# A change to a kernel

A Trainium2 kernel in Tile. Each change is traced through the code before it is run; then its result is given, and at the end why.

## The inputs

From the reference program:

~~~python
D_MODEL = 1024
BATCH = 1
SEQ = 256
DEPTH = 2
GRID_W = 64
CTX_LEN = 256
MLA_HEADS = 8
QK_NOPE = 64
QK_ROPE = 32
V_HEAD = 64
Q_LORA = 384
KV_LORA = 256
ROPE_BASE = 10000.0
Q_BLOCK = 128
MLA_SCALE = (QK_NOPE + QK_ROPE) ** -0.5
MLSTM_HEADS = 4
MQK = 64
MV = 128
CHUNK = 64
FGATE_BIAS_LO = 3.0
FGATE_BIAS_HI = 6.0
N_GROUPS = 4
EXPERTS_PER_GROUP = 8
N_EXPERTS = N_GROUPS * EXPERTS_PER_GROUP
TOP_K_IN_GROUP = 2
D_EXPERT = 256
DEEPNORM_ALPHA = (2 * DEPTH) ** 0.25
DEEPNORM_BETA = (8 * DEPTH) ** -0.25
LN_EPS = 1e-6
IN_SIZES = (Q_LORA, KV_LORA + QK_ROPE, MLSTM_HEADS * MQK, MLSTM_HEADS * MQK,
            MLSTM_HEADS * MV, MLSTM_HEADS * MV, 4 * MLSTM_HEADS, 2 * D_MODEL)
D_IN = sum(IN_SIZES)
F32 = jnp.float32
kernel_name = 'hybrid_mla_mlstm_hmoe_dit'
_drawn_inputs = setup_inputs
def setup_inputs(seed: int = 0) -> dict:
    key = jax.random.key(seed)
    ks = iter(jax.random.split(key, 40))
    L, D = DEPTH, D_MODEL
    def nrm(shape, scale):
        return jax.random.normal(next(ks), shape, F32) * scale
    def gain(shape):
        return 1.0 + nrm(shape, 0.05)
    fg = jnp.linspace(FGATE_BIAS_LO, FGATE_BIAS_HI, MLSTM_HEADS, dtype=F32)
    b_gates = jnp.concatenate([nrm((L, MLSTM_HEADS), 0.1), fg + nrm((L, MLSTM_HEADS), 0.1),
                               nrm((L, MLSTM_HEADS), 0.1), fg + nrm((L, MLSTM_HEADS), 0.1)], axis=-1)
    return {
        'x': nrm((BATCH, SEQ, D), 1.0),
        'c': nrm((BATCH, D), 1.0),
        'ctx': nrm((BATCH, CTX_LEN, D), 1.0),
        'c_ctx': nrm((D,), 1.0),
        'w_ada': nrm((L, D, 6 * D), D ** -0.5),
        'b_ada': nrm((L, 6 * D), 0.1),
        'w_in': nrm((L, D, D_IN), D ** -0.5),
        'b_gates': b_gates,
        'w_uq': nrm((L, Q_LORA, MLA_HEADS * (QK_NOPE + QK_ROPE)), Q_LORA ** -0.5),
        'w_uk': nrm((L, KV_LORA, MLA_HEADS * QK_NOPE), KV_LORA ** -0.5),
        'w_uv': nrm((L, KV_LORA, MLA_HEADS * V_HEAD), KV_LORA ** -0.5),
        'g_qn': gain((L, Q_LORA)),
        'g_kvn': gain((L, KV_LORA)),
        'g_mh': gain((L, MLSTM_HEADS * MV)),
        'w_bo_mla': nrm((L, MLA_HEADS * V_HEAD, D), (MLA_HEADS * V_HEAD) ** -0.5 * DEEPNORM_BETA),
        'w_bo_mlstm': nrm((L, MLSTM_HEADS * MV, D), (MLSTM_HEADS * MV) ** -0.5 * DEEPNORM_BETA),
        'w_out': nrm((L, D, D), D ** -0.5 * DEEPNORM_BETA),
        'ln1_g': gain((L, D)),
        'ln1_b': nrm((L, D), 0.02),
        'w_rg': nrm((L, D, N_GROUPS), D ** -0.5),
        'b_rg': nrm((L, N_GROUPS), 0.01),
        'w_re': nrm((L, D, N_EXPERTS), D ** -0.5),
        'b_re': nrm((L, N_EXPERTS), 0.01),
        'w_e_gate': nrm((L, N_EXPERTS, D, D_EXPERT), D ** -0.5),
        'w_e_up': nrm((L, N_EXPERTS, D, D_EXPERT), D ** -0.5),
        'w_e_down': nrm((L, N_EXPERTS, D_EXPERT, D), D_EXPERT ** -0.5 * DEEPNORM_BETA),
        'ln2_g': gain((L, D)),
        'ln2_b': nrm((L, D), 0.02),
    }
def setup_inputs(seed=0):
    import zlib
    import numpy as np
    out = dict(_drawn_inputs(seed))
    spreads = {}
    factors = {'w_uq': 2.898,
     'w_uk': 3.654,
     'g_qn': 8.0,
     'g_kvn': 8.0,
     'g_mh': 7.329,
     'b_rg': 4.593,
     'b_re': 3.996}
    for name, (base, spread) in spreads.items():
        noise = np.random.default_rng([zlib.crc32(name.encode()), seed]).standard_normal(out[name].shape)
        drawn = base * np.exp(spread * noise) if base else spread * noise
        out[name] = __import__('jax').numpy.asarray(drawn.astype(out[name].dtype))
    for name, factor in factors.items():
        out[name] = (out[name] * factor).astype(out[name].dtype)
    return out
~~~

## The kernel

This version passes the check below. Parts that the changes do not touch are left out, as marked.

~~~python
import math
from contextlib import ExitStack
import numpy as np
import concourse.bass as bass
import concourse.tile as tile
from concourse import mybir
F32 = mybir.dt.float32
F32R = mybir.dt.float32r
BF16 = mybir.dt.bfloat16
I32 = mybir.dt.int32
AF = mybir.ActivationFunctionType
OP = mybir.AluOpType
AX = mybir.AxisListType
D = 1024
NCTX = 256
T = 512
NT = 4
L = 2
DIN = 4272
E = 32
EPS = 1e-6
ALPHA = (2 * L) ** 0.25
# ... lines 23 to 25 left out
NSTAT = 2048
# ... lines 27 to 62 left out
INS = ["x", "c", "ctx", "c_ctx", "w_ada", "b_ada", "w_in", "b_gates", "w_uq", "w_uk", "w_uv", "g_qn", "g_kvn",
# ... lines 64 to 71 left out
class Kern:
    NW = 4
    NU = 40
    NST = 12
    NPM = 4
    UW = 516
    def __init__(self, tc, I, out, dbg=None, stop=None):
        self.tc, self.nc, self.I, self.out = tc, tc.nc, I, out
# ... lines 80 to 86 left out
    def u(self, dt=F32, name="u"):
        return self.mp.tile([128, self.UW], dt, tag="u", name=name, bufs=self.NU)[:, 0:512]
    def st(self, dt=F32, name="st"):
        return self.cp.tile([128, 512], dt, tag="st", name=name, bufs=self.NST)
    def pm(self, dt=F32, name="pm"):
        return self.cp.tile([128, 512], dt, tag="pm", name=name, bufs=self.NPM)
    def sm(self, shape, name, dt=F32, bufs=3):
        return self.cur.tile(shape, dt, tag="sm_" + name, name=name, bufs=bufs)
    def ps(self, kind="g", dt=F32):
        return self.pp.tile([128, 512], dt, tag="ps_" + kind, name="ps_" + kind, bufs=self.PSB[kind])
    def w(self, name="w"):
        if self.half is None:
            t = self.wp.tile([128, 2048], F32, tag="W", name=name, bufs=self.NW)
# ... lines 100 to 110 left out
        return self.wp.tile([128, 2048], F32, tag="W", name=name, bufs=self.NW)
    def w2(self, name="w2"):
        return self.ep.tile([128, 2048], F32, tag="W2", name=name, bufs=self.NW2)
    def rsqrt(self, out, v, name):
        self.newton(out, v, self.sm(list(v.shape), name + "_ra"))
    def newton(self, out, v, a):
        nc = self.nc
        nc.vector.tensor_scalar(out.bitcast(I32), v.bitcast(I32), -0.5, GUESS, op0=OP.mult, op1=OP.add)
        for _ in range(3):
            if v.shape[1] == 1:
                nc.vector.tensor_scalar(a, out, v, out, op0=OP.mult, op1=OP.mult)
            else:
                nc.vector.tensor_tensor(out=a, in0=out, in1=out, op=OP.mult)
                nc.vector.tensor_tensor(out=a, in0=a, in1=v, op=OP.mult)
            nc.vector.scalar_tensor_tensor(out, a, -1.5, out, op0=OP.add, op1=OP.mult)
    def sub(self, out, a, b):
# ... lines 127 to 133 stand in the diff
        pn = src.shape[0]
        hi, lo = self.pair(n, name, weights)
        def view(t):
            v = t[0:pn]
            if len(src.shape) == 3:
# ... lines 139 to 145 stand in the diff
        if n <= 256:
            a = new(F32R, name)
            return a[:, 0:n], a[:, 256:256 + n]
        return [new(F32R, name + c)[:, 0:n] for c in "hl"]
    def split_ps(self, src, hi, lo):
        self.nc.scalar.activation(hi, src, AF.Copy)
        self.nc.vector.tensor_tensor(out=lo, in0=src, in1=hi.bitcast(F32), op=OP.subtract)
    def mm3(self, out, terms):
        n = len(terms)
        for i, (ah, al, bh, bl) in enumerate(terms):
            self.nc.tensor.matmul(out, lhsT=ah, rhs=bh, start=(i == 0), stop=False)
            self.nc.tensor.matmul(out, lhsT=ah, rhs=bl, start=False, stop=False)
            self.nc.tensor.matmul(out, lhsT=al, rhs=bh, start=False, stop=(i == n - 1))
    def ln_stats(self, xs, eps=EPS):
        nc = self.nc
        n = len(xs)
        mv, r, v, a = (self.ss_tile([128, 4 if nm == "mv" else 2], nm) for nm in ("mv", "r", "v", "a"))
        mv = mv.rearrange("p (t c) -> p t c", c=2)
        for i, x in enumerate(xs):
            st = self.ss_tile([128, 2, 6], "st")
            for h in range(2):
                nc.vector.bn_stats(st[:, h], x[:, h * 512:(h + 1) * 512])
            nc.vector.bn_aggr(mv[:, i], st)
        for i in range(n):
            c = slice(i, i + 1)
            nc.vector.tensor_scalar(v[:, c], mv[:, i, 1:2], eps, 0.5, op0=OP.add, op1=OP.mult)
            self.newton(r[:, c], v[:, c], a[:, c])
        return [(mv[:, i, 0:1], r[:, i:i + 1]) for i in range(n)]
    def ln_scale(self, x):
        (mean, r), = self.ln_stats([x])
        nb = self.ss_tile([128, 1], "nb")
        self.nc.vector.scalar_tensor_tensor(nb, mean, -1.0, r, op0=OP.mult, op1=OP.mult)
        return r, nb
    def ss_tile(self, shape, name):
        return self.cp.tile(shape, F32, tag="ln_" + name, name="ln_" + name, bufs=5)
    def affine(self, dst, src, mean, r, g, b, fast):
        nc = self.nc
        if not fast:
            nb = self.ss_tile([128, 1], "nb")
            nc.vector.scalar_tensor_tensor(nb, mean, -1.0, r, op0=OP.mult, op1=OP.mult)
        for h in range(2):
            d, x = dst[h], src[h]
            if fast:
                nc.vector.scalar_tensor_tensor(d, x, mean, g[h], op0=OP.subtract, op1=OP.mult)
                nc.vector.scalar_tensor_tensor(d, d, r, b[h], op0=OP.mult, op1=OP.add)
            else:
                nc.scalar.activation(d, x, AF.Identity, scale=r, bias=nb)
                nc.gpsimd.tensor_tensor(out=d, in0=d, in1=g[h], op=OP.mult)
                nc.vector.tensor_tensor(out=d, in0=d, in1=b[h], op=OP.add)
    def router_weights(self, l):
        nc, I = self.nc, self.I
        self.wr = wr = self.cp.tile([128, 8, 36], F32, tag="wr", name="wr", bufs=1)
        self.br = self.cp.tile([128, 36], F32, tag="br", name="br", bufs=1)
        for o, w, nm in ((0, 4, "rg"), (4, 32, "re")):
            for t, src in ((wr[:, :, o:o + w], I["w_" + nm][l].rearrange("(k p) n -> p k n", p=128)),
                           (self.br[:, o:o + w], I["b_" + nm][l].partition_broadcast(128))):
                self.tc.keep_in_program_order(nc.sync.dma_start(out=t, in_=src))
        self.lgt = self.cp.tile([128, NT, 36], F32, tag="lgt", name="lgt", bufs=1)
    def logits(self, ts, out):
        nc = self.nc
        for t in ts:
            hT = []
            for g in range(2):
                p = self.ps("ta"[t % 2])
# ... lines 210 to 212 left out
                nc.scalar.activation(hT[g], p, AF.Copy)
# ... lines 214 to 216 left out
    def rows_of(self, src, name, new):
        res = []
        for h in range(2):
            t = new(name=name)
            self.nc.sync.dma_start(out=t, in_=src[h * 512:(h + 1) * 512].partition_broadcast(128))
# ... lines 222 to 227 left out
    def run(self):
        tc, nc, I = self.tc, self.nc, self.I
        with ExitStack() as ctx:
            self.cp = ctx.enter_context(tc.tile_pool(name="const", bufs=1))
            self.wp = ctx.enter_context(tc.tile_pool(name="wslots", bufs=self.NW))
            self.dp = ctx.enter_context(tc.tile_pool(name="dram", bufs=1, space=bass.MemoryType.DRAM))
            self.cur = self.cp
            self.setup()
            for l in range(L):
                self.l = l
                self.PSB = {"g": 2, "a": 3, "t": 2, "d": 1}
                self.half, self.wi = None, -1
                self.NU = 34 if l == L - 1 else 40
                with tc.tile_pool(name=f"mix{l}", bufs=1, reuse_waits="tile") as self.mp, \
                        tc.tile_pool(name=f"psx{l}", bufs=1, space=bass.MemoryType.PSUM, reuse_waits="tile") as self.pp:
                    self.cur = self.mp
                    self.mixer(l)
                if self.stop == f"mix{l}":
                    return
                self.PSB = {"g": 1, "a": 2, "t": 2, "d": 3}
                self.NW2 = 9 if l == L - 1 else 7
                self.spare = [self.X01] if l == L - 1 else []
                with tc.tile_pool(name=f"moe{l}", bufs=1, reuse_waits="tile") as self.ep, \
                        tc.tile_pool(name=f"psm{l}", bufs=1, space=bass.MemoryType.PSUM, reuse_waits="tile") as self.pp:
                    self.cur = self.ep
                    self.moe(l)
                if self.stop == f"moe{l}":
                    return
    def setup(self):
        nc, I = self.nc, self.I
        cst = self.cst = self.cp.tile([128, N_CST - C_CAPF], F32, name="cst")
        self.X01 = self.cp.tile([128, 2 * D], F32, name="X01")
        self.X = [self.X01[:, t * D:(t + 1) * D] if t < 2 else self.cp.tile([128, D], F32, name=f"X{t}") for t in range(NT)]
        self.cr = self.cp.tile([128, 2, 8], F32, name="cr")
        nc.sync.dma_start(out=self.cr[:, 0], in_=I["c_ctx"].rearrange("(p k) -> p k", k=8))
        nc.sync.dma_start(out=self.cr[:, 1], in_=I["c"].rearrange("o (p k) -> p (o k)", k=8))
        for t in range(NT):
            src = I["ctx"] if t < 2 else I["x"]
            nc.scalar.dma_start(out=self.X[t], in_=src[0, (t % 2) * 128:(t % 2) * 128 + 128, :])
            if t == 0:
                self.ident = self.cp.tile([128, 128], F32, name="ident")
                nc.scalar.dma_start(out=self.ident, in_=I["cst"][:, C_ID:C_ID + 128])
        self.capf = cst[:, C_CAPF - C_CAPF:C_CAPF - C_CAPF + 128]
        self.capb = cst[:, C_CAPB - C_CAPF:C_CAPB - C_CAPF + 128]
        self.misc = cst[:, C_MISC - C_CAPF:C_MISC - C_CAPF + N_MISC]
        self.identr = self.cp.tile([64, 64], F32R, name="identr")
        nc.scalar.activation(self.identr, self.ident[0:64, 0:64], AF.Copy)
        self.sT = self.cp.tile([128, 8, 32], F32, name="sT")
        nc.gpsimd.memset(self.sT, 0.0)
        th = self.sm([128, 2, 8], "th")
        nc.scalar.activation(th, self.cr, AF.Tanh, scale=0.5)
        nc.vector.scalar_tensor_tensor(th, th, 1.0, self.cr, op0=OP.add, op1=OP.mult)
# ... lines 280 to 285 stand in the diff
        self.onesb = self.cp.tile([128, 128], BF16, name="onesb")
        nc.vector.memset(self.onesb, 1.0)
        self.zr = self.zeros[0:64].to_broadcast([64, 512])
        self.small = []
        for l in range(L):
            bg, gq, gk = (self.cp.tile([128, w], F32, name=f"{nm}{l}") for nm, w in (("bg", 16), ("gq", 3), ("gk", 2)))
            self.bcast(bg, I["b_gates"][l])
            nc.gpsimd.dma_start(out=gq, in_=I["g_qn"][l].rearrange("(k p) -> p k", p=128))
            nc.gpsimd.dma_start(out=gk, in_=I["g_kvn"][l].rearrange("(k p) -> p k", p=128))
            self.small.append((bg, gq, gk))
        self.ss = [self.cp.tile([128, 2, 2, 8], F32, name=f"ss{l}") for l in range(L)]
    def ada(self, l, g, late=False):
        nc, I = self.nc, self.I
        wv = I["w_ada"][l].rearrange("(p k) n -> k p n", k=8)
        ps = self.ps("d")
        def bias():
# ... lines 302 to 308 stand in the diff
        for kb in range(8):
            if late:
                t = self.wm("wada")
                wt = self.halves2(t)
            else:
                wt = [self.w("wada") for c in range(2)]
            for c in range(2):
                d = nc.sync.dma_start(out=wt[c], in_=wv[kb][:, g * 2048 + c * 1024:g * 2048 + c * 1024 + 1024])
                if late:
                    self.tc.keep_in_program_order(d)
            for c in range(4):
                nc.tensor.matmul(ps[32 * c:32 * c + 32], lhsT=self.sT[:, kb],
                                 rhs=wt[c // 2][:, (c % 2) * 512:(c % 2) * 512 + 512],
                                 start=(kb == 0), stop=(kb == 7))
            if kb < 7:
                yield
        bt = bias() if bt is None else bt
        nc.vector.tensor_tensor(out=bt, in0=ps, in1=bt, op=OP.add)
        if g == 0:
            self.ada_cols(l, bt)
        for r in range(2):
            dst = self.ada_d[l][r:r + 1, g * 2048:g * 2048 + 2048].rearrange("o (c n) -> (o c) n", c=4)
            (nc.gpsimd if l else nc.sync).dma_start(out=dst, in_=bt[r:128:32])
        yield
    def ada_cols(self, l, o):
        nc = self.nc
        p = self.ps("t")
# ... lines 336 to 342 left out
    def ada_row(self, l, r, w):
        return self.ada_d[l][r, w * D:(w + 1) * D]
    def bcast(self, dst, row):
        self.nc.gpsimd.dma_start(out=dst, in_=row.partition_broadcast(128))
# ... lines 347 to 351 left out
    def chain(*gs):
        for g in gs:
            yield from g
    @staticmethod
    def weave(main, steps, fills):
        done = [0.0] * len(fills)
        for i in range(steps):
            next(main, None)
            for j, (g, n) in enumerate(fills):
                want = n * (i + 1) / steps
                while done[j] < want:
                    done[j] += 1
                    next(g, None)
    def load_cols(self, src, c0, n, extra=None):
        nk = src.shape[0] // 128
        tot = n + (extra[1] if extra else 0)
        kt = 1024 // tot
        kt = 4 if kt >= 4 else kt
        sv = src.rearrange("(k p) n -> p k n", p=128)
        res = []
        for k in range(0, nk, kt):
            v = self.w("wc")[:, 0:kt * tot].rearrange("p (k n) -> p k n", k=kt)
            for o, c, m in [(0, c0, n)] + ([(n, *extra)] if extra else []):
# ... lines 375 to 381 stand in the diff
                v = v[:, :, cols]
            nk, n = v.shape[1:]
# ... lines 384 to 390 stand in the diff
        tc, nc, I = self.tc, self.nc, self.I
        last = l == L - 1
        QT = [2, 3] if last else [0, 1, 2, 3]
        nq = len(QT) * 128
        q0 = QT[0] * 128
        mp = self.mp
        win = I["w_in"][l]
# ... lines 398 to 403 stand in the diff
            next(ada0)
# ... lines 405 to 411 stand in the diff
            for g in range(2):
                xn = (self.u if l else self.st)(name="xn")
                nc.scalar.activation(xn, self.X[t][:, g * 512:g * 512 + 512], AF.Identity, scale=r, bias=nb)
                p = self.ps("t")
                for k in range(4):
                    nc.tensor.transpose(p[:, k * 128:(k + 1) * 128], xn[:, k * 128:(k + 1) * 128], self.ident)
                if l == 0:
                    xT[t, g] = self.u(name="xT")
                    nc.scalar.activation(xT[t, g], p, AF.Copy)
                    continue
                oh, ol = hh[:, 4 * g:4 * g + 4, ts], hl[:, 4 * g:4 * g + 4, ts]
                pv = p.rearrange("p (k c) -> p k c", k=4)
                h = self.pm(name="h").rearrange("p (k c) -> p k c", k=4)
                ss = self.ss[l]
                for k in range(4):
                    k8 = 4 * g + k
                    sc, sh = ss[:, t // 2, 1, k8:k8 + 1], ss[:, t // 2, 0, k8:k8 + 1]
                    if k < 2:
                        nc.scalar.activation(h[:, k], pv[:, k], AF.Identity, scale=sc, bias=sh)
                    else:
# ... lines 432 to 440 stand in the diff
            wkr = self.wsplit(vkr)
            ss = self.ss[l]
            for k in range(8):
                h = self.pm(name="h")
                c = slice(k % 4 * 128, k % 4 * 128 + 128)
                for t in range(NT):
                    s = slice(t * 128, t * 128 + 128)
                    sc, sh = ss[:, t // 2, 1, k:k + 1], ss[:, t // 2, 0, k:k + 1]
                    if t == 3:
                        nc.gpsimd.tensor_scalar(h[:, s], xT[t, k // 4][:, c], sc, sh, op0=OP.mult, op1=OP.add)
                    elif t == 1:
                        nc.scalar.activation(h[:, s], xT[t, k // 4][:, c], AF.Identity, scale=sc, bias=sh)
                    else:
                        nc.vector.tensor_scalar(h[:, s], xT[t, k // 4][:, c], sc, sh, op0=OP.mult, op1=OP.add)
# ... lines 455 to 480 stand in the diff
        GN = 2 * l
        for dst, c0, t0, n, sc in ((mk, 928, 0, T, 1.0), (mq, 672, q0, nq, 0.125)):
            v = self.load_cols(win, c0, 256)
            for b in range(2):
                p = cm(v, b, t0, n)
                a = self.u(name="mqk")
                nc.scalar.activation(a[:, 0:n], p[:, 0:n], AF.Copy, scale=sc)
# ... lines 488 to 504 stand in the diff
                v = self.load_cols(win, 1696 + c * 256, 256)
                for t, p in tm(v, QT):
                    for i in range(2):
                        nc.scalar.activation(tpo[2 * c + i][:, t], p[:, i * 128:i * 128 + 128], AF.Tanh, scale=0.5)
                    yield
        qd = {}
        def kd_cols():
            for t in QT:
                qd[t] = self.u(name="qd")
            v = self.load_cols(win, 256, 256)
            for t, p in tm(v, range(NT)):
                if t in QT:
                    nc.scalar.activation(qd[t][:, 256:384], p[:, 0:128], AF.Copy)
                nc.vector.tensor_copy(kd[t][:, 0:128], p[:, 128:256])
                yield
        def qd_cols():
            v = self.load_cols(win, 0, 256)
            for t, p in tm(v, QT):
                nc.scalar.activation(qd[t][:, 0:256], p[:, 0:256], AF.Copy)
                yield
        def gate_cols(i, tg):
            for b2 in range(4):
                va = self.load_cols(win, (2224, 3248)[i] + b2 * 256, 256)
                for b in range(2):
                    p = cm(va, b, q0, nq)
                    if not last:
# ... lines 531 to 534 left out
                    nc.scalar.activation(tg[2 * b2 + b], p[:, 0:nq], AF.Tanh, scale=0.5)
                    yield
        def gated(i, src, stash, ahead=None):
            tgs = {} if ahead is None else ahead
            cols = gate_cols(i, tgs) if ahead is None else None
            for b2 in range(4):
                vo = self.load_cols(I[("w_bo_mla", "w_bo_mlstm")[i]][l], b2 * 256, 256)
                for b in range(2):
                    if cols:
                        next(cols)
                        yield
                    tg = tgs[2 * b2 + b]
                    ws = self.wsplit(vo, slice(b * 128, b * 128 + 128))
                    p = self.ps("g")
                    self.mm3(p[:, 0:nq], [(ws[k][0], ws[k][1], src[k][0][:, 0:nq], src[k][1][:, 0:nq])
                                          for k in range(4)])
                    nc.vector.scalar_tensor_tensor(tg, tg, 1.0, p[:, 0:nq], op0=OP.add, op1=OP.mult)
                    stash(2 * b2 + b, tg)
                    yield
        yB, yh, yl = {}, {}, {}
        def fin(m, tg):
            nc.gpsimd.tensor_tensor(out=tg, in0=tg, in1=yB[m], op=OP.add)
            yh[m], yl[m] = self.split_sb(tg, "y")
            if l == 0:
# ... lines 559 to 565 stand in the diff
        A = self.mla_setup(l, QT, qd, kd, krg[:, :, 0:32])
        tgB = {} if last else None
        parts = {"p": po_cols, "k": kd_cols, "K": A["kvn"], "v": A["kv"], "q": qd_cols, "Q": A["qnn"], "n": A["qn"],
# ... lines 569 to 577 stand in the diff
        fill = gated(1, hmT, lambda m, tg: yB.__setitem__(m, tg), tgB)
        ada10 = self.ada(1, 0) if l == 0 else iter(())
        att = A["attend"](oT)
        next(att)
        run(mlstm)
        self.weave(att, 7, [(fill, 10 if last else 14), (ada10, NA)])
        run(att)
        run(fill)
# ... lines 586 to 588 left out
        def load_rows():
            rows["g"] = self.rows_of(I["ln1_g"][l], "lg", self.u)
            rows["b"] = self.rows_of(I["ln1_b"][l], "lb", self.u)
# ... lines 592 to 594 left out
        def out_cols():
            for c in range(4):
                v, = self.load_cols(I["w_out"][l][c * 256:(c + 1) * 256], 0, 512)
                wo[0].extend(self.split_sb(v[:, k], "wo") for k in range(2))
                yield
        fill = out_cols()
        for i, _ in enumerate(gated(0, oT, fin)):
            if i == LR:
                load_rows()
            if i % 2 and i > 8:
                next(fill, None)
        run(fill)
# ... lines 607 to 611 left out
        self.tab = {r: [self.rows_of(self.ada_row(l, r, w), "tab", self.st) for w in (4, 3)] for r in kinds}
        wh = mp.tile([128, 8, 512], F32R, tag="hT", name="woh", bufs=2)
        wl = mp.tile([128, 8, 512], F32R, tag="hT", name="wol", bufs=2)
        for c, v in enumerate(self.load_cols(I["w_out"][l], 512, 512)):
            for k in range(2):
                k8 = 2 * c + k
                nc.scalar.activation(wh[:, k8], v[:, k], AF.Copy)
                self.sub(wl[:, k8], v[:, k], wh[:, k8].bitcast(F32))
# ... lines 620 to 622 left out
        def project(t, h):
            hs = slice(h * 512, h * 512 + 512)
            s = slice((t - QT[0]) * 128, (t - QT[0]) * 128 + 128)
            X = self.X[t][:, hs]
            p = self.ps("g")
            self.mm3(p, [(yh[k][:, s], yl[k][:, s], wo[h][k][0], wo[h][k][1]) for k in range(8)])
            a = self.pm(name="yo")
            nc.vector.scalar_tensor_tensor(a, p, 0.5 / ALPHA, g1[t // 2][h], op0=OP.mult, op1=OP.mult)
            eng = nc.vector if t == QT[-1] and h else nc.gpsimd
            return eng.tensor_tensor(out=X, in0=X, in1=a, op=OP.add)
        def norms(ts):
            for t, (mean, r) in zip(ts, self.ln_stats([self.X[t] for t in ts], EPS / ALPHA ** 2)):
                X2 = self.halves(self.X[t])
                self.affine(X2, X2, mean, r, lg, lb, str(t) in F1)
            for t, (mean, r) in zip(ts, self.ln_stats([self.X[t] for t in ts])):
                tab = self.tab[t // 2]
                self.h2[t] = [self.st(name="h2") for _ in range(2)]
                self.affine(self.h2[t], self.halves(self.X[t]), mean, r, tab[0], tab[1], str(t) in F2)
# ... lines 641 to 643 left out
        for t in QT:
            for h in range(2):
                done = project(t, h)
                if t == 2 and not last and h == 0:
# ... lines 648 to 654 left out
        pl = self.ps("a")
        for i in range(0, len(QT), 2):
            self.logits(QT[i:i + 2], pl)
        nq_ = slice(QT[0], NT)
        nc.vector.tensor_tensor(out=self.lgt[:, nq_], in0=pl[:, 0:NT * 36].rearrange("p (t c) -> p t c", t=NT)[:, nq_],
                                in1=self.br[:, None, :].to_broadcast([128, len(QT), 36]), op=OP.add)
        if not last:
            run(ada10)
        for t in QT:
            self.dump(f"x1_{l}_{t}", self.X[t])
    def gates(self, l, pg):
        nc, I = self.nc, self.I
        sm = self.sm
        bg = self.small[l][0]
        gb = sm([128, NT, 16], "gb", bufs=1)
        nc.vector.tensor_tensor(out=gb, in0=pg, in1=bg[:, None, :].to_broadcast([128, NT, 16]), op=OP.add)
# ... lines 671 to 676 left out
        nc.scalar.activation(ab, ab, AF.Exp, scale=-1.0)
        nc.vector.tensor_scalar(z, ab, 2.0, None, op0=OP.add)
        nc.vector.reciprocal(z, z)
# ... lines 680 to 688 left out
        gv = ga.rearrange("p (t x d c) -> p t x d c", t=NT, x=2, d=2)
# ... lines 690 to 692 left out
        yield
        p = self.ps("t")
        for t in range(NT):
# ... lines 696 to 698 left out
        def unrev(dst, src, p0, s0, fn):
            for lo, hi in ((0, 256), (256, 512)):
                rv = slice(hi - 1, lo - 1 if lo else None, -1)
                fn(dst[p0:p0 + 32, lo:hi], src[s0:s0 + 32, rv])
# ... lines 703 to 731 left out
    def mlstm(self, l, QT, gates, mq, mk, V1, tpo, out):
        nc, I = self.nc, self.I
# ... lines 734 to 741 left out
        def weights(h):
            b, ro = h // 2, 64 * (h % 2)
            nb = []
# ... lines 745 to 752 left out
            for s in range(NT):
# ... lines 754 to 764 left out
                for d in range(2):
# ... lines 766 to 768 left out
                    def cols(a, e, o):
# ... lines 770 to 778 left out
                    for a, e in runs([t for t in reach if t != s]):
                        nc.scalar.activation(wt[:, cols(a, e, off)], nb[d][:, (a - q0) * 128:(e - q0) * 128], AF.Exp,
                                             bias=ucol)
# ... lines 782 to 791 left out
        def values(h):
            hm = self.u(name="hm").rearrange("p (t c) -> p t c", t=4)
            for t in QT:
# ... lines 795 to 808 left out
                st = self.sm([128, 6], "hst", bufs=4)
# ... lines 810 to 812 left out
        def finish(h, hm):
# ... lines 814 to 827 left out
            hi, lo = self.pair(nq, "hmT")
# ... lines 829 to 841 left out
    def mla_setup(self, l, QT, qd, kd, kr):
        nc, I = self.nc, self.I
# ... lines 844 to 846 left out
        sm = self.sm
        _, gq, gk = self.small[l]
        S = {}
# ... lines 850 to 872 left out
        def kv_part():
            vk, = self.load_cols(I["w_uk"][l], 0, 512)
            vv, = self.load_cols(I["w_uv"][l], 0, 512)
# ... lines 876 to 886 left out
            k2 = self.pm(name="k2")[:, 0:256].rearrange("p (t c) -> p t c", t=NT)
# ... lines 888 to 923 left out
        def query(h):
# ... lines 925 to 930 left out
            src = S["uq"][:, :, (h % 2) * 96:(h % 2) * 96 + 96]
# ... lines 932 to 943 left out
        def soft(h):
            for grp in ([0, 1], [2], [3]):
# ... lines 946 to 960 left out
                for i in range(ng):
                    nc.scalar.activation(P[:, i * nk:i * nk + nk], sv[:, i], AF.Exp, scale=SCALE,
                                         bias=mx[:, i:i + 1], accum_out=su[:, i:i + 1])
# ... lines 964 to 987 left out
        def mix(hp, res):
# ... lines 989 to 995 left out
            hi, lo = self.pair(nq, "o")
# ... lines 997 to 1015 left out
    def route(self, l, QT):
        nc, I, sm, misc = self.nc, self.I, self.sm, self.misc
# ... lines 1018 to 1100 left out
        nc, sm, misc, V = self.nc, self.sm, self.misc, self.nc.vector
# ... lines 1102 to 1121 left out
    def moe(self, l):
        tc, nc, I, sm, ep = self.tc, self.nc, self.I, self.sm, self.ep
        last = l == L - 1
        QT = [2, 3] if last else [0, 1, 2, 3]
# ... lines 1126 to 1136 left out
        def load(es):
            res = {}
            for c in range(2):
                for e in es:
                    wt = self.wm("we")
                    r0 = (l * E + e) * 128
# ... lines 1143 to 1148 left out
        def load_down(es, by_cols):
            res = {}
            wt = {e: self.wm("we") for e in es}
            for c in range(2):
                for e in es:
                    w = wt[e][:, c * 1024:c * 1024 + 1024]
                    r0 = (l * E + e) * 128
                    if by_cols:
                        src = we[2][r0:r0 + 128].rearrange("p (k n) -> p k n", k=2)[:, :, c * 512:c * 512 + 512]
                        nc.sync.dma_start(out=w.rearrange("p (k n) -> p k n", k=2), in_=src)
                    else:
                        nc.sync.dma_start(out=w, in_=we[2][r0:r0 + 128, c * 1024:(c + 1) * 1024])
# ... lines 1161 to 1164 left out
        def load_indexed(ob, new=None):
# ... lines 1166 to 1170 left out
            if new is None:
                for k in range(8):
                    wt = self.st(name="wx")
# ... lines 1174 to 1176 left out
                for c in range(2):
                    for h in range(2):
                        Wd[0, c, h] = self.st(name="wx")
# ... lines 1180 to 1198 left out
        xrs = [ep.tile([128, D], F32, tag=f"xr{i}", name="xr", bufs=1) for i in range(3)]
        for x in xrs:
            nc.gpsimd.memset(x, 0.0)
        xi = [0]
        def gather(tok, m, x=None):
            ti = sm([128, 1], "ti", I32)
            if x is None:
                x = xrs[xi[0] % 3]
                xi[0] += 1
# ... lines 1208 to 1212 left out
        def turn(x, m):
            xs = ep.tile([128, 8, 128], F32, tag="xs", name="xs", bufs=2)
            xv = x.rearrange("s (p k) -> s k p", k=8)
            for h in range(2):
                p = self.ps("t")
# ... lines 1218 to 1220 left out
                nc.scalar.activation(xs[:, 4 * h:4 * h + 4, 0:m], pv, AF.Copy)
# ... lines 1222 to 1228 left out
        def who(s0, sfx=""):
            o = []
            for nm, by in (("tk", lambda c: iot[:, 0:N]), ("ws", lambda c: rows[:, 2 + c, 0:N])):
                v = sm([128, 3], nm + sfx, bufs=1 if sfx else 4)
                for c in range(2):
                    b_ = self.pm(name="pb")
                    nc.vector.scalar_tensor_tensor(b_[:, 0:N], rows[:, c, 0:N], float(s0), by(c),
                                                   op0=OP.is_equal, op1=OP.mult, accum_out=v[:, c:c + 1])
# ... lines 1237 to 1239 left out
        def up(xs, W, ne, ws):
            m = 64 * ne
            p = self.ps("g")
# ... lines 1243 to 1248 left out
            nc.vector.scalar_tensor_tensor(si[0:m], si[0:m], ws[0:m], p[0:m, 256:512], op0=OP.mult, op1=OP.mult)
            return si
        def hidden(si, ne):
            m = 64 * ne
            t = self.ps("t")
# ... lines 1254 to 1256 left out
            nc.scalar.activation(hT_[:, :, 0:m], t[:, 0:256].rearrange("p (c s) -> p c s", c=2)[:, :, 0:m], AF.Copy)
            return hT_
        def down(hT_, W, ne):
            m = 64 * ne
            yh, yl = ([self.st(F32R, nm) for h in range(2)] for nm in ("yh", "yl"))
            for h in range(2):
                p = self.ps("a")
# ... lines 1264 to 1270 left out
        def combine(parts, sums=None):
            for i, t in enumerate(QT):
                for h in range(2):
                    hs = slice(h * 512, h * 512 + 512)
                    p = self.ps("d")
# ... lines 1276 to 1279 left out
                    a = self.pm(name="acc") if sums else ep.tile([128, 512], F32, tag="acc", name="acc", bufs=2)
                    nc.vector.tensor_tensor(out=a, in0=p, in1=g2[t // 2][h], op=OP.mult)
                    X = self.X[t][:, hs]
                    if sums:
                        nc.vector.scalar_tensor_tensor(X, a, 1.0, X, op0=OP.mult, op1=OP.add,
                                                       accum_out=sums[t][:, h:h + 1])
                    else:
                        nc.gpsimd.tensor_tensor(out=X, in0=X, in1=a, op=OP.add)
# ... lines 1288 to 1298 stand in the diff
            tok, ws = who(NSTAT + 64 * ob, "" if new else "x")
            xs = turn(gather(tok, 64, None if new else xrs[2]), 64)
            yh, yl = down(hidden(up(xs, W, 1, ws), 1), Wd, 1)
            self.drain(combine([(place(NSTAT + 64 * ob), yh, yl, 64)]))
        done = []
        hid = None
        comb = iter(())
        def finish(hid):
# ... lines 1307 to 1311 left out
        def fetch(j):
            tok, ws = who(128 * j)
            return ws, gather(tok, 128)
# ... lines 1315 to 1317 left out
        o0, om = (0, 8) if last else (1, 16)
# ... lines 1319 to 1325 left out
        with tc.manual_schedule(engines={eng.PE}):
            xs = turn(got[0][1], 128)
            for j in range(E // 2):
                W = load([2 * j, 2 * j + 1])
                ws, _ = got.pop(j)
                si = up(xs, W, 2, ws)
# ... lines 1332 to 1337 left out
                if len(done) == 2 or last and done and j == E // 2 - 1:
                    self.drain(comb)
                    comb = combine(done)
                    done = []
                for _ in range(n):
                    next(comb, None)
                hid = hidden(si, 2), j
                if j == 3:
                    self.drain(comb)
# ... lines 1347 to 1352 stand in the diff
        lg, lb = ln2[:, 0:D], ln2[:, D:2 * D]
        self.drain(comb)
        sums = {t: sm([128, 3], "sum", bufs=n) for t in QT}
        comb = combine(done, sums)
        for t in QT:
            for h in range(2):
                next(comb)
            X = self.X[t]
            nm, s2 = self.ss_tile([128, 4], "mv")[:, 0:1], sums[t][:, 2:3]
            nc.vector.tensor_scalar(nm, sums[t][:, 0:1], sums[t][:, 1:2], -1.0 / D, op0=OP.add, op1=OP.mult)
            r = stats(X, nm, EPS / ALPHA ** 2)
            nc.vector.scalar_tensor_tensor(X, X, nm, lg, op0=OP.add, op1=OP.mult)
            if last:
                for h in range(2):
                    hs = slice(h * 512, h * 512 + 512)
                    nc.vector.scalar_tensor_tensor(X[:, hs], X[:, hs], r, lb[:, hs], op0=OP.mult, op1=OP.add)
                    nc.sync.dma_start(out=self.out[0, (t - 2) * 128:(t - 1) * 128, hs], in_=X[:, hs])
                continue
            nc.vector.scalar_tensor_tensor(X, X, r, lb, op0=OP.mult, op1=OP.add, accum_out=s2)
            self.dump(f"x2_{l}_{t}", X)
            nm, nb = self.ss_tile([128, 4], "mv")[:, 0:1], self.ss_tile([128, 1], "nb")
            nc.vector.tensor_scalar(nm, s2, -1.0 / D, None, op0=OP.mult)
            r = stats(X, nm, EPS)
            nc.vector.tensor_tensor(out=nb, in0=nm, in1=r, op=OP.mult)
            self.nlx[t] = (r, nb)
        if not last:
            self.drain(self.ada(1, 1, True))
            self.half = None
def kernel(**inputs):
# ... lines 1382 to 1384 left out
    arrays, I = {}, {}
    allin = {n: np.ascontiguousarray(inputs[n]) for n in INS}
    allin["cst"] = const_table()
    for n, a in allin.items():
        arrays[f"in_{n}"] = a
        I[n] = nc.dram_tensor(f"in_{n}", a.shape, mybir.dt.from_np(a.dtype), kind="ExternalInput").ap()
    out = nc.dram_tensor("out_0", (1, 256, D), F32, kind="ExternalOutput").ap()
    with tile.TileContext(nc, schedule_with_timeline_sim=True) as tc:
        Kern(tc, I, out).run()
    r = _run(nc, [arrays], core_ids=[0])
    return r.results[0]["out_0"]
~~~

## The check

Each version is built for the chip and then run in the instruction-level simulator with its race detector on. The run must end, and the outputs must be finite and agree with the reference within bounds. A version can fail by a data race, a semaphore race, a deadlock, NaN or inf, wrong values, a read of memory that it has not written, or a refusal by the build. The simulator fills memory that was never written with NaN and refuses most reads of bytes that still belong to an earlier tile. Tile gives a tile its slot at its first write; tiles of one tag take their slots in the order in which the code first writes them, while other ready work may be reordered; a deadlock over slots is found when the kernel is built.

## Change 1, to the kernel above

~~~diff
--- before.py
+++ after.py
@@ -127,7 +127,7 @@
         self.rr += 1
         eng = self.nc.gpsimd if self.rr % 3 == 0 else self.nc.vector
         eng.tensor_tensor(out=out, in0=a, in1=b, op=OP.subtract)
-    def split_sb(self, src, name="s", weights=False):
+    def split_sb(self, src, name="s", weights=False, pool=False):
         n = 1
         for s in src.shape[1:]:
             n *= s
@@ -139,7 +139,10 @@
                 v = v.rearrange("p (a b) -> p a b", a=src.shape[1])
             return v
         self.nc.scalar.activation(view(hi), src, AF.Copy)
-        self.sub(view(lo), src, view(hi).bitcast(F32))
+        if pool:
+            self.nc.gpsimd.tensor_tensor(out=view(lo), in0=src, in1=view(hi).bitcast(F32), op=OP.subtract)
+        else:
+            self.sub(view(lo), src, view(hi).bitcast(F32))
         return view(hi), view(lo)
     def pair(self, n, name, weights=False):
         new = self.st if weights else self.u
@@ -280,6 +283,10 @@
         nc.vector.tensor_scalar(self.sT[:, :, 0:2].rearrange("p k r -> p r k"), th, 0.5, None, op0=OP.mult)
         self.h2_d = [self.dp.tile([(NT - 2 * l) * 128, D], F32, name=f"h2d{l}") for l in range(L)]
         self.ada_d = [self.dp.tile([2, 6 * D], F32, name=f"ada{l}") for l in range(L)]
+        self.eps = {}
+        for e in (EPS, EPS / ALPHA ** 2):
+            self.eps[e] = self.cp.tile([128, 1], F32, name=f"eps{len(self.eps)}")
+            nc.gpsimd.memset(self.eps[e], e)
         self.zeros = self.cp.tile([128, 1], F32, name="zeros")
         nc.gpsimd.memset(self.zeros, 0.0)
         self.trib = self.cp.tile([128, 128], BF16, name="trib")
@@ -302,7 +309,8 @@
             bt = self.pm(name="bada") if late else (self.u(name="bada") if first else self.w("bada")[:, 0:512])
             for c in range(4):
                 a = g * 2048 + c * 512
-                nc.sync.dma_start(out=bt[32 * c:32 * c + 32], in_=I["b_ada"][l, a:a + 512].partition_broadcast(32))
+                (nc.gpsimd if late else nc.sync).dma_start(out=bt[32 * c:32 * c + 32],
+                                                           in_=I["b_ada"][l, a:a + 512].partition_broadcast(32))
             return bt
         first = l == 0 and g == 0
         bt = bias() if first else None
@@ -375,7 +383,7 @@
                 self.nc.sync.dma_start(out=v[:, :, o:o + m], in_=sv[:, k:k + kt, c:c + m])
             res.append(v)
         return res
-    def wsplit(self, vs, cols=None):
+    def wsplit(self, vs, cols=None, far=False):
         res = []
         for v in vs:
             if cols is not None:
@@ -384,7 +392,7 @@
             step = 512 // n
             for k in range(0, nk, step):
                 m = min(step, nk - k)
-                h, lo = self.split_sb(v[:, k:k + m], "ws", True)
+                h, lo = self.split_sb(v[:, k:k + m], "ws", not far, far)
                 res += [(h[:, i], lo[:, i]) for i in range(m)]
         return res
     def mixer(self, l):
@@ -398,6 +406,29 @@
         run = self.drain
         hh = mp.tile([128, 8, 512], F32R, tag="hT", name="hTh", bufs=2)
         hl = mp.tile([128, 8, 512], F32R, tag="hT", name="hTl", bufs=2)
+        def tm(v, toks, ws=None):
+            ws = ws or self.wsplit(v)
+            n = v[0].shape[2]
+            for t in toks:
+                p = self.ps("g")
+                s = slice(t * 128, t * 128 + 128)
+                self.mm3(p[:, 0:n], [(hh[:, k, s], hl[:, k, s], ws[k][0], ws[k][1]) for k in range(8)])
+                yield t, p
+        def start_tiles():
+            k2 = [self.u(name="kd") for i in range(2)]
+            V1.extend(mp.tile([128, self.UW], F32, tag="u", name="v1", bufs=self.NU).rearrange("p (a b) -> p a b", a=NT)
+                      for h in range(4))
+            for h in range(4):
+                nc.gpsimd.memset(V1[h][:, :, 128:129], 1.0)
+            return (self.sm([128, NT, 48], "krg", bufs=1),
+                    {t: k2[t // 2][:, (t % 2) * 256:(t % 2) * 256 + 256] for t in range(NT)}, k2)
+        def kr_out(t, p):
+            nc.scalar.activation(kd[t][:, 128:256], p[:, 0:128], AF.Copy)
+            nc.vector.tensor_copy(krg[:, t], p[:, 128:176])
+        def mv_out(c, t, p):
+            for i in range(2):
+                nc.scalar.activation(V1[2 * c + i][:, t, 0:128], p[:, i * 128:i * 128 + 128], AF.Copy)
+        V1 = []
         xT = {}
         if l == 0:
             ada0 = self.ada(0, 0)
@@ -405,7 +436,9 @@
         else:
             vkr = self.load_cols(win, 512, 160, (2208, 96))
             wkr = self.wsplit(vkr)
-            ada0 = self.ada(1, 2)
+            krg, kd, kd2 = start_tiles()
+            vv = [self.load_cols(win, 1184 + c * 256, 256) for c in range(2)]
+            wmv = []
         for t in range(NT):
             r, nb = self.nlx[t] if l else self.ln_scale(self.X[t])
             ts = slice(t * 128, t * 128 + 128)
@@ -432,9 +465,14 @@
                         nc.vector.tensor_scalar(h[:, k], pv[:, k], sc, sh, op0=OP.mult, op1=OP.add)
                 nc.scalar.activation(oh, h, AF.Copy)
                 self.sub(ol, h, oh.bitcast(F32))
-                next(ada0)
-        run(ada0)
+            if l:
+                if t == 0:
+                    wmv = [self.wsplit(v, None, True) for v in vv]
+                kr_out(t, next(tm(vkr, [t], wkr))[1])
+                for c in range(2):
+                    mv_out(c, t, next(tm(vv[c], [t], wmv[c]))[1])
         if l == 0:
+            run(ada0)
             tc.keep_in_program_order(nc.sync.dma_start(out=self.cst, in_=I["cst"][:, C_CAPF:]))
             nc.vector.tensor_copy(self.trib, self.cst[:, C_TRI - C_CAPF:C_TRI - C_CAPF + 128])
             vkr = self.load_cols(win, 512, 160, (2208, 96))
@@ -455,26 +493,16 @@
                 nc.scalar.activation(hh[:, k], h, AF.Copy)
                 self.sub(hl[:, k], h, hh[:, k].bitcast(F32))
                 self.dump(f"h{k}", h)
-        def tm(v, toks, ws=None):
-            ws = ws or self.wsplit(v)
-            n = v[0].shape[2]
-            for t in toks:
-                p = self.ps("g")
-                s = slice(t * 128, t * 128 + 128)
-                self.mm3(p[:, 0:n], [(hh[:, k, s], hl[:, k, s], ws[k][0], ws[k][1]) for k in range(8)])
-                yield t, p
         def cm(v, b, toks0, n):
             ws = self.wsplit(v, slice(b * 128, b * 128 + 128))
             p = self.ps("g")
             s = slice(toks0, toks0 + n)
             self.mm3(p[:, 0:n], [(ws[k][0], ws[k][1], hh[:, k, s], hl[:, k, s]) for k in range(8)])
             return p
-        krg = self.sm([128, NT, 48], "krg", bufs=1)
-        kd2 = [self.u(name="kd") for i in range(2)]
-        kd = {t: kd2[t // 2][:, (t % 2) * 256:(t % 2) * 256 + 256] for t in range(NT)}
-        for t, p in tm(vkr, range(NT), wkr):
-            nc.scalar.activation(kd[t][:, 128:256], p[:, 0:128], AF.Copy)
-            nc.vector.tensor_copy(krg[:, t], p[:, 128:176])
+        if l == 0:
+            krg, kd, kd2 = start_tiles()
+            for t, p in tm(vkr, range(NT), wkr):
+                kr_out(t, p)
         gen = self.gates(l, krg[:, :, 32:48])
         next(gen)
         mq, mk = [], []
@@ -488,17 +516,12 @@
                 dst.append(a)
                 if (dst is mk, b) == ((True, 1), (False, 0), (False, 1))[GN]:
                     next(gen)
-        V1 = [mp.tile([128, self.UW], F32, tag="u", name="v1", bufs=self.NU).rearrange("p (a b) -> p a b", a=NT)
-              for h in range(4)]
         tpo = [self.u(name="tpo").rearrange("p (a b) -> p a b", a=4) for h in range(4)]
-        for h in range(4):
-            nc.gpsimd.memset(V1[h][:, :, 128:129], 1.0)
         def mv_cols():
-            for c in range(2):
+            for c in range(0 if l else 2):
                 v = self.load_cols(win, 1184 + c * 256, 256)
                 for t, p in tm(v, range(NT)):
-                    for i in range(2):
-                        nc.scalar.activation(V1[2 * c + i][:, t, 0:128], p[:, i * 128:i * 128 + 128], AF.Copy)
+                    mv_out(c, t, p)
                     yield
         def po_cols():
             for c in range(2):
@@ -559,7 +582,7 @@
                 self.dump(f"y{m}", tg)
         fill = mv_cols()
         for _ in range(4):
-            next(fill)
+            next(fill, None)
         gates = next(gen)
         run(fill)
         hmT = [None] * 4
@@ -569,9 +592,9 @@
                  "g": lambda: gate_cols(1, tgB)}
         fill = [parts[x]() for x in ("kKqQpvng" if last else "kKqQpvn")]
         fill = self.chain(*fill)
-        fill2 = self.chain(*[self.ada(0, g) for g in (1, 2)]) if l == 0 else iter(())
+        fill2 = self.chain(*[self.ada(0, g) for g in (1, 2)]) if l == 0 else self.ada(1, 2)
         mlstm = self.mlstm(l, QT, gates, mq, mk, V1, tpo, hmT)
-        self.weave(mlstm, 10, [(fill, 32 if last else 34), (fill2, 16)])
+        self.weave(mlstm, 10, [(fill, 32 if last else 34), (fill2, 8 if last else 16)])
         run(fill)
         run(fill2)
         oT = [None] * 4
@@ -1288,11 +1311,14 @@
                     yield
         def stats(X, nm, eps):
             v, a, r = (self.ss_tile([128, 2], x) for x in "var")
-            q, v, a, r = v[:, 1:2], v[:, 0:1], a[:, 0:1], r[:, 0:1]
-            xi[0] += 1
-            nc.scalar.activation(xrs[xi[0] % 3], X, AF.Square, bias=nm, accum_out=q)
-            nc.vector.tensor_scalar(v, q, 0.5 / D, 0.5 * eps, op0=OP.mult, op1=OP.add)
-            self.newton(r, v, a)
+            q, v, a, r0, r = v[:, 1:2], v[:, 0:1], a[:, 0:1], r[:, 0:1], r[:, 1:2]
+            junk = self.cp.tile([128, 1024], BF16, tag="st", name="junk", bufs=self.NST)
+            nc.scalar.activation(junk, X, AF.Square, bias=nm, accum_out=q)
+            nc.scalar.activation(r0, q, AF.Sqrt, scale=1.0 / D, bias=self.eps[eps])
+            nc.vector.tensor_scalar(v, q, -0.5 / D, -0.5 * eps, op0=OP.mult, op1=OP.add)
+            nc.vector.reciprocal(r0, r0)
+            nc.vector.tensor_scalar(a, r0, v, r0, op0=OP.mult, op1=OP.mult)
+            nc.vector.scalar_tensor_tensor(r, a, 1.5, r0, op0=OP.add, op1=OP.mult)
             return r
         def extra(ob, new=None):
             W, Wd = load_indexed(ob, new)
@@ -1347,6 +1373,8 @@
                     if not last:
                         extra(0, self.wm)
         finish(hid)
+        warm = self.ss_tile([128, 1], "nb")
+        nc.scalar.activation(warm, self.eps[EPS], AF.Sqrt)
         ln2 = self.wm("ln2")
         for i, nm in enumerate(("ln2_g", "ln2_b")):
             nc.sync.dma_start(out=ln2[:, i * D:i * D + D], in_=I[nm][l].partition_broadcast(128))
~~~

### Trace

Step 1. The hunks, in order.
- `split_sb` gains `pool`, which sends the low-part subtract to GpSimd.
- `setup` adds `self.eps`, two [128,1] F32 tiles in `cp`.
- Late `ada` bias DMAs move to the GpSimd queue.
- `wsplit` gains `far`: `u` tiles instead of `st`, subtract on GpSimd.
- `mixer` defines `tm`, `start_tiles`, `kr_out`, `mv_out` early. Layer 1 loads `vv` before the token loop and projects kr and mv per token.
- `ada(1, 2)` moves from that loop to `fill2`.
- `V1`, `kd`, `krg` are made earlier; `mv_cols` is empty when l is 1.
- `stats` uses a BF16 `junk` tile of tag `st`, then Sqrt, reciprocal and one Newton step.
- `warm` issues a Sqrt before `ln2`.

Step 2. Are the `split_sb` operands legal? In `wsplit(v, None, True)`, `src` is v[:, k:k+2], [128,2,256] in SBUF. `n` is 512, so `pair` returns two F32R tiles, viewed as (2,256). GpSimd reads and writes SBUF only, and `sub` already sends every third such subtract to GpSimd with the same types. Legal.

Step 3. Names. Is `krg` or `kd` read before it is bound? Layer 1: `krg, kd, kd2 = start_tiles()` precedes the loop. Layer 0: the same line precedes `for t, p in tm(vkr, range(NT), wkr)`. `V1 = []` precedes both calls and `extend` fills it once per layer. `ada0` now exists only in layer 0, and both its remaining uses sit under `l == 0`. The per-token block is outside the `g` loop, so layer 0's `continue` does not matter to it.

Step 4. Does `tm` for token t read unwritten `hh`? For t=0, g=0 writes k 0..3 and g=1 writes k 4..7 in columns 0..127 through `oh`, `ol`. Only then does `next(tm(vkr, [0], wkr))` read hh[:, k, 0:128] for k 0..7. t=1 and t=3 read 128..255 and 384..511 after their own writes. Each `next` emits all 24 matmuls before yielding `p`, and dropping the generator loses nothing.

Step 5. Coverage of V1. Token t, c=0 writes V1[0], V1[1]; c=1 writes V1[2], V1[3], columns 0:128. The memset writes column 128. After t=3 every [t, 0:129] is filled: 4 × 129 = 516 = `UW`. kd[t][:, 128:256] comes from `kr_out`, and 0:128 still comes from `kd_cols`. Nothing stays unwritten.

Step 6. `W` slots at the start of layer 1, four in all. `vkr`: 256 columns, kt=4, nk=8, so two halves of one tile. `wkr` is split next, which frees it. `vv` needs 2+2=4 halves, so two tiles. These two take free slots beside that of `vkr`. `wmv` at t=0 frees both. No other `self.w` call falls between, because `ada(1, 2)` left the loop. This closes on the order of those lines.

Step 7. `u` and `st` slots. `wmv`: per `vv` list, 2 halves × 2 splits × 2 parts = 8, so 16. V1 takes 4, kd 2, `xn` one or two at a time: about 24 of 34. After the loop `wmv` is dead once the t=3 matmuls end, so `mk`, `mq`, `tpo` can at worst wait on PE work that is ahead of them. `wkr` takes 8 of 12 `st` slots, and layer 1's `xn` is a `u` tile, so the loop asks for no more `st`. In layer 0 V1 comes earlier, with the same number of tiles, in a pool of 40.

Step 8. Could `ada(1, 2)` beside the fills deadlock? It holds the only `d` bank through the weave. In layer 0 `ada(0, 1)` and `ada(0, 2)` do the same beside the same `mlstm` and parts. New is `gate_cols` beside it: during the kb loads `va` holds two halves of one W tile over its yield, `ada` needs one tile per kb, total two. Its matmuls free these at once. `w("bada")` follows the kb=7 matmuls. The bodies of some parts are left out, among them the lifetime of `S["uq"]`; the printed lines show no fifth W holder.

Step 9. Is `ada_d[1]` written before it is read? g=2 covers columns 4096..6143, rows w=4 and 5. `run(fill2)` completes it, before `self.tab` reads w=4 and 3. w=3 comes from `ada(1, 1, True)` at the end of layer 0. The DRAM tiles are tracked, so the reads wait. ada yields eight times, and `fill2` asks for 8; `run` takes the rest.

Step 10. The bias DMA on GpSimd: the destination is a fresh `pm` tile, read by `tensor_tensor(out=bt, in0=ps, in1=bt)`. Two issuing queues give no order, but Tile's semaphore on the tile does.

Step 11. `junk` size: 1024 × 2 = 2048 bytes, equal to 512 × 4, so the `st` slot does not grow. Are slots free? At the end layer 0 has `done` = [14, 15], 2 × 4 = 8 `st` tiles, while the previous `comb` is drained. Layer 1 has [15], 4 tiles. Four slots at least remain if no other `st` tile lives; layer 1's `load_indexed` takes 8 + 4 = 12, which shows no standing tenant there. `junk` is never read and frees after its write. Per the Trainium skill's page on ScalarE activation tables, the accumulator adds fp32 results, and `q` is F32, so the BF16 output does not cut the sum.

Step 12. Arithmetic of `stats`. s = q/D + eps; r0 = 1/sqrt(s); v = -0.5·s; a = -0.5·s·r0²; r = (a + 1.5)·r0. This is Newton's step with the right sign. The Trainium skill's page on ScalarE measures Sqrt at up to 58 ULP; one quadratic step leaves rounding only. Keys `EPS` and `EPS / ALPHA ** 2` are the same expressions at set and lookup. The names `eps0` and `eps1` differ, since `len` is taken before the insert. Both memsets precede use.

Step 13. Do `ln_r` and `ln_nb` with 5 buffers suffice? Four `r` tiles are kept in `self.nlx`. At t=3 three are kept plus one temporary, then the fourth. r0 is column 0 and r column 1, so r0 scratch does not touch the kept value. `warm` takes one `ln_nb` slot, is unread, and frees before the four kept `nb` tiles fill it.

Step 14. Space: two 32-byte slots are added; the full total cannot be formed from the printed lines.

Step 15. No fault was found. The riskiest new access is the W and `d` traffic of `ada(1, 2)` beside `gate_cols`, closed by the count 1 + 1 against `NW = 4`, with hidden lines as the remaining doubt. The version is expected to pass.

Verdict before the run: it passes the check (chance of passing: 82 in 100).

### Result

The version passed the check.

## Why change 1 passed

A near version deadlocked:

~~~text
DeadlockException: Deadlock detected!
Tile eps_90 (needed by I-91, InstMemset from kernel.py::289) is waiting for a slot of tag 'eps' (without tag= or offset=, a tile's tag is its name) of pool 'const' (bufs=1); all of that tag's slots are held by eps_88.
Tile wc_10566 (needed by I-10567, InstDMACopy from kernel.py::383) is waiting for a slot of tag 'W' of pool 'wslots' (bufs=4); all of that tag's slots are held by ln2_9778, wc_10036, wc_10068, wc_10071.
If the tiles on a line above must be live at the same time, raise bufs= for their tag or give some of them another tag.
  line 1420, in kernel: with tile.TileContext(nc, schedule_with_timeline_sim=True) as tc:
~~~

From that version to this one:

~~~diff
--- before.py
+++ after.py
@@ -286,5 +286,5 @@
         self.eps = {}
         for e in (EPS, EPS / ALPHA ** 2):
-            self.eps[e] = self.cp.tile([128, 1], F32, name="eps")
+            self.eps[e] = self.cp.tile([128, 1], F32, name=f"eps{len(self.eps)}")
             nc.gpsimd.memset(self.eps[e], e)
         self.zeros = self.cp.tile([128, 1], F32, name="zeros")
~~~

The place most easily broken is the pair of constants in `setup`. Pool `const` has `bufs=1`, and the message states the rule: without `tag=` or `offset=`, a tile's tag is its name. Both tiles must stay live into the end of layer 1: `stats` reads them through `bias=self.eps[eps]`, and `warm` reads `self.eps[EPS]`. `name=f"eps{len(self.eps)}"` is evaluated before the insert, so it gives `eps0` and `eps1`: two tags, one slot each.

The near version named both `eps`. `eps_88` kept the only slot because later `Sqrt` activations read it, so the memset of `eps_90` never got one. The second line of the message is likely the consequence. The first `stats` call of each token needs `EPS / ALPHA ** 2`, which is `eps_90`. The `scalar_tensor_tensor` that reads `lb`, a view of `ln2`, takes that result as `r`. `ln2_9778` therefore kept its W slot, and with three `wc` tiles all four were held when `wc_10566` asked. Only the name differs between the two versions, so the W traffic was not itself at fault.

The trace in hindsight. Step 12 decided it: "The names `eps0` and `eps1` differ, since `len` is taken before the insert". It did not add that each of these names is also a tag with one slot in `const`, and step 15 ranked the W traffic as riskiest instead. Recounted: `wmv` 16 `u` tiles, `ada` eight yields, V1 516 columns. Step 6 counted W slots without `ln2`, which the message shows in that tag; it is released once the layer 0 norms finish. Steps 8 and 11 rested on left-out lines, step 11 also on a guess about other `st` tenants. The pass settles those slot doubts and the space sum of step 14 for the build. Chip behaviour was not run.

To carry over. When a change creates long-lived tiles in a loop without `tag=` in a pool with `bufs=1`, check that each gets its own name, because the name is the tag and later readers hold its only slot.
